# A change to a kernel

A Trainium2 kernel in raw Bass. Each change is traced through the code before it is run; then its result is given, and at the end why.

## The inputs

From the reference program:

~~~python
D_MODEL = 1024
BATCH = 1
SEQ = 512
DEPTH = 2
DEC_BATCH = 8
DEC_SEQ = 8
PAST_LEN = 256
PAGE_SIZE = 128
N_HEADS_A = 8
HEAD_DIM_A = 64
WIDTH_A = N_HEADS_A * HEAD_DIM_A
Q_BLOCK = 128
WIDTH_B = 512
N_BLOCKS_B = 8
BLOCK_B = WIDTH_B // N_BLOCKS_B
CONV_B = 4
LRU_C = 8.0
WIDTH_C = 512
CONV_C = 3
N_BRANCH = 3
FFN_HIDDEN = 2816
RMS_EPS = 1e-6
IN_SIZES = (WIDTH_A, WIDTH_A, WIDTH_A, N_HEADS_A, WIDTH_B, WIDTH_B, WIDTH_C, WIDTH_C, WIDTH_C, N_BRANCH * D_MODEL)
N_IN = 3 * WIDTH_A + N_HEADS_A + 2 * WIDTH_B + 3 * WIDTH_C + N_BRANCH * D_MODEL
N_MIX = WIDTH_A + WIDTH_B + WIDTH_C
kernel_name = 'fox_rglru_shortconv_macaron_step'
~~~

The reference program's inputs, by name, type and shape:

~~~text
x_prompt: float32 [1, 512, 1024]
x_sample: float32 [8, 8, 1024]
cache_k: float32 [20, 2, 128, 8, 64]
cache_v: float32 [20, 2, 128, 8, 64]
cache_logf: float32 [20, 2, 128, 8]
state_lru_h: float32 [8, 2, 512]
state_lru_conv: float32 [8, 2, 3, 512]
state_sc_conv: float32 [8, 2, 2, 512]
page_table: int32 [8, 2]
ffn1_norm: float32 [2, 1024]
ffn1_w_in: float32 [2, 1024, 5632]
ffn1_w_out: float32 [2, 2816, 1024]
mix_norm: float32 [2, 1024]
w_in: float32 [2, 1024, 7176]
b_forget: float32 [2, 8]
q_norm: float32 [2, 64]
k_norm: float32 [2, 64]
lru_conv_w: float32 [2, 4, 512]
lru_conv_b: float32 [2, 512]
lru_wa: float32 [2, 8, 64, 64]
lru_ba: float32 [2, 512]
lru_wx: float32 [2, 8, 64, 64]
lru_bx: float32 [2, 512]
lru_lambda: float32 [2, 512]
sc_conv_w: float32 [2, 3, 512]
w_branch: float32 [2, 1536, 1024]
w_out: float32 [2, 1024, 1024]
ffn2_norm: float32 [2, 1024]
ffn2_w_in: float32 [2, 1024, 5632]
ffn2_w_out: float32 [2, 2816, 1024]
~~~

## The kernel

This version passes the check below. Parts that the changes do not touch are left out, as marked.

~~~python
from contextlib import ExitStack
import concourse.bass as bass
import numpy as np
from concourse import mybir
F32 = mybir.dt.float32
F32R = mybir.dt.float32r
BF16 = mybir.dt.bfloat16
I32 = mybir.dt.int32
ALU = mybir.AluOpType
ACT = mybir.ActivationFunctionType
AX = mybir.AxisListType
P = 128
D = 1024
KD = D // P
DEPTH = 2
SEQ = 512
QB = SEQ // P
SB, ST = 8, 8
NS = SB * ST
N = SEQ + NS
HF = N // 2
H, HD = 8, 64
PAIRS = H // 2
WID = 512
FFN = 2816
EPS = 1e-6
PAGE = 128
NPG = 2
PAST = NPG * PAGE
N_IN = 3 * WID + H + 2 * WID + 3 * WID + 3 * D
COL_Q, COL_K, COL_V, COL_F = 0, WID, 2 * WID, 3 * WID
COL_BX = COL_F + H
COL_BY, COL_SB, COL_SC, COL_SX, COL_G = (COL_BX + WID * n for n in range(1, 6))
CONV_B, CONV_C = 4, 3
HB_, HC_ = CONV_B - 1, CONV_C - 1
STEP_B, STEP_C = HB_ + ST, HC_ + ST
UB, UC = HB_ + SEQ + SB * STEP_B, HC_ + SEQ + SB * STEP_C
XB, XCW = UB - HB_, UC - HC_
SB0, SC0 = HB_ + SEQ, HC_ + SEQ
R_CW, R_CB, R_BA, R_BX, R_LAM, R_SW, R_H0, R_CS, R_SS, NR = 0, 4, 5, 6, 7, 8, 11, 19, 43, 59
O_HP, O_CP, O_SP, O_HS, O_CS, O_SS, NO = 0, 1, 4, 6, 14, 38, 54
C_ID, C_ONE, C_BONE, C_IND, C_MREP, C_REP, C_SEL, C_M12 = 0, 128, 256, 384, 896, 960, 1088, 1104
C_KEEP = 1106
C_MD, C_MS = C_KEEP, C_KEEP + P
NCONST = C_KEEP + 2 * P
NEG = -1e30
F_W = 2 * H
class Stage:
    def __init__(self, plan, steps, units, tiles):
        assert steps == 1 or (units % 2 == 0 and tiles % 4 == 0)
        self.steps, self.units, self.tiles = steps, units, tiles
        self.first_unit, self.first_tile = plan["units"], plan["tiles"]
        plan["units"] += steps * units
        plan["tiles"] += steps * tiles
        self.plan = plan
    def slot(self, k):
        return (self.first_tile + k) % 4
    def turn(self, k, layer, step=0):
        whole = self.plan["layer_tiles"] // 4
        return layer * whole + step * (self.tiles // 4) + (self.plan["before"] + self.first_tile + k) // 4
    def unit(self, k, layer, step=0):
        return layer * self.plan["layer_units"] + step * self.units + self.first_unit + k
    def unit_slot(self, k):
        return (self.first_unit + k) % 2
AHEAD = 3
PRE_TILES = 12
# ... lines 67 to 69 left out
    def ffn(name):
        s[name + "norm"] = Stage(plan, 1, 0, 1)
        s[name] = []
        for pairs in (4, 4, 3):
            s[name].append((Stage(plan, pairs, 2, 4), Stage(plan, 2, 2, 4), 2 * pairs))
# ... lines 75 to 87 left out
def sequences(buf, first, step, at, n):
    return buf[:, first:first + SB * step].rearrange("p (s c) -> p s c", c=step)[:, :, at:at + n]
def one_each(buf, at):
    return buf[:, SB0:SB0 + SB * STEP_B].rearrange("p (s c) -> p s c", c=STEP_B)[:, :, at]
def build(nc, t_in, t_out):
    S, plan = make_plan()
    with ExitStack() as ctx:
        ctx.enter_context(nc.allow_non_contiguous_dma(reason="one value per partition: forget biases"))
        def sem(name):
            return ctx.enter_context(nc.semaphore(name))
        def sb(name, shape, dt=F32, where=ctx):
            return where.enter_context(nc.sbuf_tensor(name, shape, dt))
        ps = [ctx.enter_context(nc.psum_tensor(f"ps{i}", [P, 2, 512], F32)) for i in range(4)]
        x = sb("x", [P, KD, N])
        hh = sb("hh", [P, KD, N], F32R)
        hl = sb("hl", [P, KD, N], F32R)
        wraw = sb("wraw", [P, 2, KD * 256])
        whi = sb("whi", [P, 2, KD * P], F32R)
        wlo = sb("wlo", [P, 2, KD * P], F32R)
# ... lines 107 to 112 left out
        gain = sb("gain", [P, 26])
# ... lines 114 to 118 left out
        eps = sb("eps", [P, 2])
# ... lines 120 to 125 left out
        tmp = [sb(f"tmp{i}", [P, UB + 1]) for i in range(7)]
        ident = const[:, C_ID:C_ID + P]
        ones = const[:, C_ONE:C_ONE + P]
        bones = const[:, C_BONE:C_BONE + P]
# ... lines 130 to 143 left out
                kv = sb("kv", [P, SB * NPG, P], F32, m2)
                kpt = sb("kpt", [P, SB * PAST], F32, m2)
                prob = [sb(f"prob{i}", [P, 10 * P], F32, m2) for i in range(2)]
                probt = sb("probt", [P, 10 * P], F32, m2)
                probs = sb("probs", [P, 3 * P], F32, m2)
                probst = sb("probst", [P, 3 * P], F32, m2)
                qp = sb("qp", [P, N], F32, m2)
                kp = sb("kp", [P, N], F32, m2)
# ... lines 152 to 160 left out
                vp = sb("vp", [P, 5, P], F32, m2)
# ... lines 162 to 176 left out
        filled = [sem(f"filled{i}") for i in range(4)]
        freed = [sem(f"freed{i}") for i in range(4)]
# ... lines 179 to 189 left out
        qk_squared, qk_ready = sem("qk_squared"), sem("qk_ready")
        conv_in, xc_ready = sem("conv_in"), sem("xc_ready")
        max_ready, exp_ready, prob_ready = sem("max_ready"), sem("exp_ready"), sem("prob_ready")
        pv_done, vp_ready = sem("pv_done"), sem("vp_ready")
        gates_ready, root_in, root_ready = sem("gates_ready"), sem("root_in"), sem("root_ready")
        f_ready = sem("f_ready")
        oh_ready, o_ready = sem("oh_ready"), sem("o_ready")
        merged_ready, mh_ready, m_ready = sem("merged_ready"), sem("mh_ready"), sem("m_ready")
        y_stored = sem("y_stored")
        def wait_apart(eng, what, value):
            if not isinstance(value, int):
                value = eng.snap(value)
                eng.compute_val(value)
            eng.wait_ge(pre_done, 1)
            eng.wait_ge(what, value)
        def cols(k):
            return ps[k][:, :, 0:HF]
        def two(ap):
            return ap.rearrange("p (b n) -> p b n", b=2)
        def raw_tile(u, j, rowwise=False):
            if rowwise:
                return wraw[:, u, j * 4 * P:(j + 1) * 4 * P].rearrange("p (k c) -> p k c", c=P)
            return wraw[:, u, :].rearrange("p (k c) -> p k c", c=256)[:, :, j * P:(j + 1) * P]
        def split_tile(buf, j, rowwise=False):
            n = 4 if rowwise else KD
            return buf[:, j, 0:n * P].rearrange("p (k c) -> p k c", c=P)
        def ahead(st, k):
            k2 = k + 2
            rowwise = st is S["pair"] and k2 in (6, 7)
            return k2 // 2, k2 % 2, rowwise
        block = ctx.enter_context(nc.Block())
        @block.sync
        def _(sp):
# ... lines 223 to 243 left out
            def load(st, k, L, i, *parts):
                n = st.unit(k, L, i)
                u = st.unit_slot(k)
                sp.wait_ge(lo_ready, n * 2 - 2 + AHEAD)
                at = 0
                for name, k0, kc, c0, nc_ in parts:
                    src = t_in[name].rearrange("l (k p) n -> l p k n", p=P)[bass.ds(L, 1), :, k0:k0 + kc, bass.ds(c0, nc_)]
                    width = sum(q[4] for q in parts)
                    dst = wraw[:, u, 0:KD * width].rearrange("p (k c) -> p k c", c=width)[:, 0:kc, at:at + nc_]
                    sp.dma_start(dst, src.rearrange("l p k n -> p (l k) n")).then_inc(unit_loaded[u], 32 // len(parts))
                    at += nc_
            def ffn(name, L):
                w1, w2 = name + "_w_in", name + "_w_out"
                done = 0
                for st_in, st_out, kc in S[name]:
                    with sp.Fori(0, st_in.steps) as i:
                        load(st_in, 0, L, i, (w1, 0, KD, i * 256 + done * P, 256))
                        load(st_in, 1, L, i, (w1, 0, KD, i * 256 + (done * P + FFN), 256))
                    with sp.Fori(0, 2) as i:
                        for k in range(2):
                            load(st_out, k, L, i, (w2, done, kc, i * 512 + 256 * k, 256))
                    done += kc
            sp.wait_ge(pages_loaded, 16)
            with sp.Fori(0, DEPTH) as L:
# ... lines 268 to 277 left out
                for s in range(SB):
                    for g in range(NPG):
                        page = sp.value_load(pages[0:1, s * NPG + g:s * NPG + g + 1], min_val=0, max_val=t_in["cache_k"].shape[0] - 1)
                        src = t_in["cache_logf"][bass.ds(page, 1), bass.ds(L, 1), :, :].rearrange("a b t h -> (a b t) h")
                        sp.dma_start(lfp[:, g, s * H:(s + 1) * H], src).then_inc(lfp_loaded, 16)
                pr = S["pair"]
                with sp.Fori(0, PAIRS) as p:
                    def pages_of(name):
                        for s in range(SB):
                            for g in range(NPG):
                                page = sp.value_load(pages[0:1, s * NPG + g:s * NPG + g + 1], min_val=0, max_val=t_in["cache_k"].shape[0] - 1)
                                src = t_in[name].rearrange("a l t h d -> a l t (h d)")[bass.ds(page, 1), bass.ds(L, 1), :, bass.ds(p * P, P)]
                                sp.dma_start(kv[:, s * NPG + g, :], src.rearrange("a b t n -> (a b t) n")).then_inc(kv_loaded, 16)
                    load(pr, 0, L, p, ("w_in", 0, KD, p * P + COL_Q, P), ("w_in", 0, KD, p * P + COL_K, P))
                    load(pr, 1, L, p, ("w_in", 0, KD, p * P + COL_BX, P), ("w_in", 0, KD, p * P + COL_BY, P))
                    wait_apart(sp, filled[pr.slot(20)], pr.turn(20, L, p) - 5)
                    pages_of("cache_k")
                    load(pr, 2, L, p, ("w_in", 0, KD, p * P + COL_SC, P), ("w_in", 0, KD, p * P + COL_SX, P))
                    wait_apart(sp, filled[pr.slot(3)], pr.turn(3, L, p) + 1)
                    pages_of("cache_v")
                    load(pr, 3, L, p, ("w_in", 0, KD, p * P + COL_SB, P))
                    sp.wait_ge(filled[pr.slot(12)], pr.turn(12, L, p) + 1)
                    for j, name in enumerate(("lru_wa", "lru_wx")):
                        for e in range(2):
                            src = t_in[name][bass.ds(L, 1), bass.ds(p * 2 + e, 1), :, :].rearrange("a b i j -> (a b i) j")
                            sp.dma_start(wab[HD * e:HD * (e + 1), j, HD * e:HD * (e + 1)], src).then_inc(wab_loaded, 16)
                mg = S["merge"]
                with sp.Fori(0, mg.steps) as i:
# ... lines 306 to 328 left out
        def _(pe):
            def wait_psum(st, k, L, i=0):
                pe.wait_ge(freed[st.slot(k)], st.turn(k, L, i))
            def wait_weights(st, w, L, i=0):
                pe.wait_ge(lo_ready, st.unit(0, L, i) * 2 + (w + 1 + AHEAD))
            def project(slot, w, chunks, rhs_hi, rhs_lo, start=True, stop=True):
                for c, k in enumerate(chunks):
                    for half in range(2):
                        span = slice(half * HF, half * HF + HF)
                        out = ps[slot][:, half, 0:HF]
                        wh, wl = whi[:, w % 2, c * P:(c + 1) * P], wlo[:, w % 2, c * P:(c + 1) * P]
                        pe.matmul(out, wh, rhs_hi[:, k, span], start=(start and c == 0), stop=False)
                        pe.matmul(out, wh, rhs_lo[:, k, span], start=False, stop=False)
                        last = pe.matmul(out, wl, rhs_hi[:, k, span], start=False, stop=(stop and c == len(chunks) - 1))
                return last
            def plain(st, k, w, chunks, rhs_hi, rhs_lo, L, i=0):
                wait_weights(st, w, L, i)
                wait_psum(st, k, L, i)
                project(st.slot(k), w, chunks, rhs_hi, rhs_lo).then_inc(filled[st.slot(k)], 1)
            def norm(st, n, L):
                pe.wait_ge(sq_added, L * 24 + 8 * (n + 1))
                wait_psum(st, 0, L)
                for half in range(2):
                    last = pe.matmul(ps[st.slot(0)][:, half, 0:HF], ones, tmp[6][:, half * HF:half * HF + HF],
                                     start=True, stop=True)
                last.then_inc(filled[st.slot(0)], 1)
# ... lines 355 to 388 left out
            with pe.Fori(0, DEPTH) as L:
# ... lines 390 to 437 left out
                with pe.Fori(0, PAIRS) as p:
                    it = L * PAIRS + p
                    plain(pr, 0, 0, range(KD), hh, hl, L, p)
                    plain(pr, 1, 1, range(KD), hh, hl, L, p)
                    pe.wait_ge(kv_loaded, it * 512 + 256)
                    for k in (2, 3):
                        wait_psum(pr, k, L, p)
                        for g in range(8):
                            last = pe.transpose(ps[pr.slot(k)][:, g // 4, (g % 4) * P:(g % 4 + 1) * P], kv[:, (k - 2) * 8 + g, :], ident)
                        last.then_inc(filled[pr.slot(k)], 1)
                    for k in (4, 5):
                        pe.wait_ge(qk_squared, it * 2 + (k - 3))
                        wait_psum(pr, k, L, p)
                        for half in range(2):
                            last = pe.matmul(ps[pr.slot(k)][:, half, 0:HF], bones, tmp[k - 4][:, half * HF:half * HF + HF], start=True, stop=True)
                        last.then_inc(filled[pr.slot(k)], 1)
                    plain(pr, 6, 2, range(KD), hh, hl, L, p)
                    plain(pr, 7, 3, range(KD), hh, hl, L, p)
                    pe.wait_ge(qk_ready, it + 1)
                    for e in range(2):
                        for qb in range(QB):
# ... lines 459 to 468 left out
                            if qb % 2:
                                last.then_inc(filled[pr.slot(k)], 1)
                    wait_psum(pr, 12, L, p)
                    for k in (2, 3):
                        pe.wait_ge(freed[pr.slot(k)], pr.turn(k, L, p) + 1)
                    out = ps[pr.slot(12)][:, 0, :]
                    pe.matmul(out[:, 0:3 * P], lhss[:], rhss[:], start=True, stop=False, skip_group_check=True)
# ... lines 476 to 487 left out
                    plain(pr, 14, 5, range(KD), hh, hl, L, p)
                    pe.wait_ge(xc_ready, it + 1)
                    pe.wait_ge(wab_loaded, it * 64 + 64)
                    for k in (15, 16):
# ... lines 492 to 498 left out
                    def transposed(e, k0):
                        pe.wait_ge(prob_ready, it * 3 + (e + 1))
                        for kb in range(QB):
                            k = k0 + kb // 2
                            if kb % 2 == 0:
                                wait_psum(pr, k, L, p)
                            for qb in range(kb, QB):
                                last = pe.transpose(ps[pr.slot(k)][:, kb % 2, (qb - kb) * P:(qb - kb + 1) * P],
                                                    prob[e][:, offs[qb] + kb * P:offs[qb] + (kb + 1) * P], ident)
                            if kb % 2:
                                last.then_inc(filled[pr.slot(k)], 1)
                    def weighted(e):
                        k = 18 + 4 * e
                        pe.wait_ge(freed[pr.slot(k)], pr.turn(k, L, p) + 1)
                        for kb in range(QB):
                            last = pe.matmul(ps[pr.slot(20)][HD * e:HD * (e + 1), 0, kb * P:SEQ], vp[:, kb, HD * e:HD * (e + 1)],
                                             probt[:, koffs[kb]:koffs[kb] + (QB - kb) * P], start=(kb == 0), stop=(kb == QB - 1),
                                             skip_group_check=True)
                        if e == 0:
                            last.then_inc(pv_done, 1)
                    transposed(0, 17)
                    wait_weights(pr, 6, L, p)
                    wait_psum(pr, 19, L, p)
                    project(pr.slot(19), 6, range(4), hh, hl, stop=False)
                    wait_weights(pr, 7, L, p)
                    project(pr.slot(19), 7, range(4, KD), hh, hl, start=False).then_inc(filled[pr.slot(19)], 1)
                    pe.wait_ge(vp_ready, it + 1)
                    wait_psum(pr, 20, L, p)
                    weighted(0)
                    transposed(1, 21)
                    pe.wait_ge(prob_ready, it * 3 + 3)
                    wait_psum(pr, 23, L, p)
                    for c in range(3):
                        last = pe.transpose(ps[pr.slot(23)][:, 0, c * P:(c + 1) * P], probs[:, c * P:(c + 1) * P], ident)
                    last.then_inc(filled[pr.slot(23)], 1)
                    weighted(1)
                    pe.wait_ge(freed[pr.slot(23)], pr.turn(23, L, p) + 1)
                    pe.wait_ge(kv_loaded, it * 512 + 512)
                    out = ps[pr.slot(20)][:, 1, :]
                    pe.matmul(out[:, 0:P], vp[:, 4, :], probst[:, 2 * P:3 * P], start=True, stop=False, skip_group_check=True)
                    for s in range(SB):
                        rs = slice(16 * s, 16 * s + 16)
                        for g in range(NPG):
                            last = pe.matmul(out[:, rs], kv[:, s * NPG + g, :], probst[:, g * P + 16 * s:g * P + 16 * s + 16],
                                             start=False, stop=(s == SB - 1 and g == NPG - 1), skip_group_check=True)
                    last.then_inc(filled[pr.slot(20)], 1)
                st = S["state"]
                pe.wait_ge(f_ready, L + 1)
                wait_apart(pe, freed[st.slot(0)], st.turn(0, L))
# ... lines 548 to 578 left out
        def _(act):
            def wait_tile(st, k, L, i=0):
                act.wait_ge(filled[st.slot(k)], st.turn(k, L, i) + 1)
            def split_ahead(st, w, k, L, i=0):
                wait_tile(st, k, L, i)
                u, j, rowwise = ahead(st, w)
                base = st.first_unit + u
                slot = base % 2
                act.wait_ge(unit_loaded[slot], L * (plan["layer_units"] // 2 * 32) + i * (st.units // 2 * 32) + (base // 2 + 1) * 32)
                act.activation(split_tile(whi, j, rowwise), raw_tile(slot, j, rowwise), ACT.Copy).then_inc(hi_ready, 1)
            def norm(st, n, L):
                wait_tile(st, 0, L)
                act.activation(two(tmp[5][:, 0:N]), cols(st.slot(0)), ACT.Sqrt, bias=eps[:, 0:1]).then_inc(freed[st.slot(0)], 1)
                for c in range(KD):
                    act.wait_ge(hf_ready, L * 24 + (8 * n + c + 1))
                    act.activation(hh[:, c, :], tmp[c % 2][:, 0:N], ACT.Copy).then_inc(hh_ready, 1)
            def out_squares(st, q0, L):
                with act.Fori(0, 2) as i:
                    for k in range(4):
                        split_ahead(st, k, k, L, i)
                        if q0 is None:
                            continue
                        act.wait_ge(freed[st.slot(k)], st.turn(k, L, i) + 1)
                        act.wait_ge(sq_added, L * 24 + i * 4 + (q0 + k - 1))
                        xm = x[:, bass.ds(i * 4 + k, 1), :].rearrange("p a n -> p (a n)")
                        act.activation(tmp[2 + k % 2][:, 0:N], xm, ACT.Square).then_inc(sq_ready, 1)
            def ffn(name, n, L):
                norm(S[name + "norm"], n, L)
                for part, (st_in, st_out, kc) in enumerate(S[name]):
                    with act.Fori(0, st_in.steps) as i:
                        for k in range(4):
                            split_ahead(st_in, k, k, L, i)
                            if k < 2:
                                act.wait_ge(freed[st_in.slot(k + 2)], st_in.turn(k + 2, L, i))
                                act.activation(two(tmp[k][:, 0:N]), cols(st_in.slot(k)), ACT.Silu).then_inc(freed[st_in.slot(k)], 1)
                    out_squares(st_out, 8 * (n + 1) if part == 2 else None, L)
# ... lines 615 to 637 left out
            with act.Fori(0, DEPTH) as L:
# ... lines 639 to 660 left out
                with act.Fori(0, PAIRS) as p:
                    it = L * PAIRS + p
                    def free(k):
                        return freed[pr.slot(k)]
                    for k in (0, 1):
                        split_ahead(pr, k, k, L, p)
                        act.activation(two(tmp[k][:, 0:N]), cols(pr.slot(k)), ACT.Square).then_inc(qk_squared, 1)
                        act.activation(two((qp, kp)[k][:]), cols(pr.slot(k)), ACT.Copy).then_inc(free(k), 1)
                    for k in (2, 3):
                        wait_tile(pr, k, L, p)
                        act.activation(kpt[:, (k - 2) * 1024:(k - 1) * 1024], ps[pr.slot(k)][:, :, :].rearrange("p b n -> p (b n)"), ACT.Copy)\
                            .then_inc(free(k), 1)
                    for k in (4, 5):
                        wait_tile(pr, k, L, p)
                        act.activation(two(tmp[k - 4][:, 0:N]), cols(pr.slot(k)), ACT.Sqrt, bias=eps[:, 0:1]).then_inc(free(k), 1)
                    split_ahead(pr, 2, 6, L, p)
                    bx = ps[pr.slot(6)]
                    act.activation(tmp[2][:, HB_:HB_ + HF], bx[:, 0, 0:HF], ACT.Copy)
                    act.activation(tmp[2][:, HB_ + HF:HB_ + SEQ], bx[:, 1, 0:SEQ - HF], ACT.Copy)
                    smp = sequences(tmp[2], SB0, STEP_B, HB_, ST)
                    act.activation(smp, bx[:, 1, SEQ - HF:HF].rearrange("p (s t) -> p s t", t=ST), ACT.Copy).then_inc(free(6), 1)
                    split_ahead(pr, 3, 7, L, p)
                    gp = o[:, bass.ds(p + 4, 1), :].rearrange("p a (b n) -> p (a b) n", b=2)
                    act.activation(gp, cols(pr.slot(7)), ACT.Gelu_apprx_tanh).then_inc(free(7), 1)
                    for e in range(2):
                        act.wait_ge(max_ready, it * 3 + (e + 1))
                        for qb in range(QB):
                            k = 8 + 2 * e + qb // 2
# ... lines 689 to 692 left out
                            if qb % 2:
                                ins.then_inc(free(k), 1)
                    act.wait_ge(max_ready, it * 3 + 3)
                    act.activation(probs[:], ps[pr.slot(12)][:, 0, 0:3 * P], ACT.Exp, bias=small[:, 8:9], accum_out=small[:, 24:25])\
                        .then_inc(exp_ready, 1)
                    act.activation(kout[:, 4, :], ps[pr.slot(12)][:, 0, 3 * P:4 * P], ACT.Copy)
                    act.activation(kout[:, 0:4, :].rearrange("p b n -> p (b n)"), ps[pr.slot(12)][:, 1, :], ACT.Copy).then_inc(free(12), 1)
                    split_ahead(pr, 4, 13, L, p)
                    act.activation(two(tmp[5][:, 0:N]), cols(pr.slot(13)), ACT.Copy).then_inc(free(13), 1)
# ... lines 702 to 711 left out
                    act.activation(tmp[4][:, 0:XB], tmp[0][:, 0:XB], ACT.Square).then_inc(gates_ready, 1)
                    def copy_pt(k0):
                        for kb in range(QB):
                            k = k0 + kb // 2
                            if kb % 2 == 0:
                                wait_tile(pr, k, L, p)
                            w = (QB - kb) * P
                            off = (0, 4 * P, 7 * P, 9 * P)[kb]
                            ins = act.activation(probt[:, off:off + w], ps[pr.slot(k)][:, kb % 2, 0:w], ACT.Copy)
                            if kb == 1:
                                ins.then_inc(free(k), 1)
                        ins.then_inc(free(k0 + 1), 1)
                    copy_pt(17)
                    act.wait_ge(root_in, it + 1)
                    act.activation(tmp[5][:, 0:XB], tmp[5][:, 0:XB], ACT.Sqrt, bias=eps[:, 1:2]).then_inc(root_ready, 1)
                    split_ahead(pr, 6, 19, L, p)
                    split_ahead(pr, 7, 19, L, p)
                    act.wait_ge(pv_done, it + 1)
                    copy_pt(21)
                    wait_tile(pr, 23, L, p)
                    act.activation(probst[:], ps[pr.slot(23)][:, 0, 0:3 * P], ACT.Copy).then_inc(free(23), 1)
                    wait_tile(pr, 20, L, p)
                    op = o[:, bass.ds(p, 1), :].rearrange("p a n -> p (a n)")
                    act.activation(op[:, 0:SEQ], ps[pr.slot(20)][:, 0, :], ACT.Copy)
                    for e in range(2):
                        hs = slice(HD * e, HD * (e + 1))
                        src = ps[pr.slot(20)][hs, 1, 0:P].rearrange("p (s c) -> p s c", c=16)[:, :, ST * e:ST * (e + 1)]
                        dst = o[hs, bass.ds(p, 1), SEQ:N].rearrange("p a (s t) -> p (a s) t", t=ST)
                        ins = act.activation(dst, src, ACT.Copy)
                    ins.then_inc(free(20), 1)
                    act.wait_ge(k_stored, it * 32 + 32)
                st = S["state"]
                wait_tile(st, 0, L)
                act.wait_ge(f_ready, L + 1)
                for c in range(12):
                    act.activation(oh[:, c, :], o[:, c, :], ACT.Copy).then_inc(oh_ready, 1)
                act.activation(frow[:, :], ps[st.slot(0)][0:NO, 0, :], ACT.Copy).then_inc(freed[st.slot(0)], 1)
                mg = S["merge"]
                with act.Fori(0, mg.steps) as i:
                    for b in range(3):
                        for j in range(4):
                            k = 4 * b + j
                            split_ahead(mg, k, k, L, i)
                            if j < 2:
                                if b:
                                    act.wait_ge(freed[mg.slot(k - 2)], mg.turn(k - 2, L, i) + 1)
                                else:
                                    act.wait_ge(freed[mg.slot(k + 10)], mg.turn(k + 10, L, i) - 2)
                                act.activation(two(tmp[j][:, 0:N]), cols(mg.slot(k)), ACT.Sigmoid).then_inc(freed[mg.slot(k)], 1)
                act.wait_ge(merged_ready, L + 1)
                for c in range(KD):
# ... lines 763 to 778 left out
        def _(dve):
            def wait_tile(st, k, L, i=0):
                dve.wait_ge(filled[st.slot(k)], st.turn(k, L, i) + 1)
            def split_ahead(st, w, L, i=0):
                u, j, rowwise = ahead(st, w)
                slot = (st.first_unit + u) % 2
                dve.wait_ge(hi_ready, st.unit(0, L, i) * 2 + (w + 3))
                dve.tensor_tensor(split_tile(wlo, j, rowwise), raw_tile(slot, j, rowwise), split_tile(whi, j, rowwise).bitcast(F32),
                                  ALU.subtract).then_inc(lo_ready, 1)
# ... lines 788 to 791 left out
                def scaled(c):
                    dve.scalar_tensor_tensor(out=tmp[c % 2][:, 0:N], in0=x[:, c, :], scalar=gain[:, 8 * n + c:8 * n + c + 1],
                                             in1=tmp[4][:, 0:N], op0=ALU.mult, op1=ALU.mult).then_inc(hf_ready, 1)
# ... lines 795 to 801 left out
            def update(st, L, half):
                with dve.Fori(0, 2) as i:
                    for k in range(4):
                        split_ahead(st, k, L, i)
                        wait_tile(st, k, L, i)
                        xm = x[:, bass.ds(i * 4 + k, 1), :].rearrange("p a (b n) -> p (a b) n", b=2)
                        dve.scalar_tensor_tensor(out=xm, in0=cols(st.slot(k)), scalar=half, in1=xm, op0=ALU.mult, op1=ALU.add)\
                            .then_inc(freed[st.slot(k)], 1)
# ... lines 810 to 876 left out
            with dve.Fori(0, DEPTH) as L:
# ... lines 878 to 940 left out
                with dve.Fori(0, PAIRS) as p:
                    it = L * PAIRS + p
                    def free(k):
                        return freed[pr.slot(k)]
                    split_ahead(pr, 0, L, p)
# ... lines 946 to 952 left out
                    dve.tensor_tensor(lhss[NS:P, :].rearrange("p (a q) -> p a q", q=ST),
                                      const[NS:P, bass.ds(p * P + C_IND, P)].rearrange("p (a q) -> p a q", q=ST),
                                      cs[NS:P, PAST:PAST + ST].rearrange("p (a q) -> p a q", a=1).to_broadcast([NS, 16, ST]), ALU.mult)
                    for k, dst in ((4, qp), (5, kp)):
                        dve.wait_ge(free(k - 4), pr.turn(k - 4, L, p) + 1)
                        dve.wait_ge(free(k), pr.turn(k, L, p) + 1)
                        t = tmp[k - 4][:, 0:N]
                        dve.reciprocal(t, t)
                        dve.drain()
                        dve.scalar_tensor_tensor(out=dst[:], in0=dst[:], scalar=gain[:, 20 + k:21 + k], in1=t, op0=ALU.mult, op1=ALU.mult)
                    dve.drain()
                    for par in range(2):
                        for e in range(2):
# ... lines 966 to 968 left out
                            ins = dve.tensor_copy(dst, src)
                    ins.then_inc(qk_ready, 1)
                    def taps(out, u, n, w0, kw, bias):
                        if bias is None:
                            dve.tensor_scalar(out[:, 0:n], u[:, 0:n], prow[:, w0:w0 + 1], None, ALU.mult)
                        else:
                            dve.tensor_scalar(out[:, 0:n], u[:, 0:n], prow[:, w0:w0 + 1], prow[:, bias:bias + 1], ALU.mult, ALU.add)
                        for j in range(1, kw):
                            dve.drain()
                            ins = dve.scalar_tensor_tensor(out=out[:, 0:n], in0=u[:, j:j + n], scalar=prow[:, w0 + j:w0 + j + 1],
                                                           in1=out[:, 0:n], op0=ALU.mult, op1=ALU.add)
                        return ins
                    split_ahead(pr, 2, L, p)
                    dve.wait_ge(free(6), pr.turn(6, L, p) + 1)
                    u = tmp[2]
                    dve.memset(u[:, 0:HB_], 0.0)
                    dve.tensor_copy(sequences(u, SB0, STEP_B, 0, HB_), prow[:, R_CS:R_CS + SB * HB_].rearrange("p (s r) -> p s r", r=HB_))
# ... lines 986 to 1032 left out
                    A, I_, R_, T_, XC_ = tmp[0], tmp[1], tmp[4], tmp[5], tmp[3]
                    dve.wait_ge(gates_ready, it + 1)
                    dve.scalar_tensor_tensor(out=T_[:, 0:XB], in0=R_[:, 0:XB], scalar=1.0, in1=T_[:, 0:XB], op0=ALU.add, op1=ALU.mult)\
                        .then_inc(root_in, 1)
                    dve.tensor_tensor(I_[:, 0:XB], I_[:, 0:XB], XC_[:, 0:XB], ALU.mult)
                    dve.drain()
                    dve.wait_ge(root_ready, it + 1)
                    dve.tensor_tensor(I_[:, 0:XB], I_[:, 0:XB], T_[:, 0:XB], ALU.mult)
                    dve.tensor_tensor(small[:, 48:56], one_each(A, 0), prow[:, R_H0:R_H0 + SB], ALU.mult)
# ... lines 1042 to 1044 left out
                    dve.drain()
                    dve.tensor_tensor_scan(R_[:, 0:XB], A[:, 0:XB], I_[:, 0:XB], 0.0, ALU.mult, ALU.add)
                    dve.drain()
                    dve.wait_ge(free(7), pr.turn(7, L, p) + 1)
                    og = o[:, bass.ds(p + 4, 1), :].rearrange("p a n -> p (a n)")
                    dve.tensor_tensor(og[:, 0:SEQ], R_[:, 0:SEQ], og[:, 0:SEQ], ALU.mult)
                    ogs = o[:, bass.ds(p + 4, 1), SEQ:N].rearrange("p a (s t) -> p (a s) t", t=ST)
                    dve.tensor_tensor(ogs, sequences(R_, SB0, STEP_B, 0, ST), ogs, ALU.mult)
                    dve.tensor_copy(fcol[:, O_HP:O_HP + 1], R_[:, SEQ - 1:SEQ])
                    dve.tensor_copy(fcol[:, O_HS:O_HS + SB], one_each(R_, ST - 1))
                    split_ahead(pr, 6, L, p)
                    split_ahead(pr, 7, L, p)
                    wait_tile(pr, 19, L, p)
                    sbp = ps[pr.slot(19)]
                    oc = o[:, bass.ds(p + 8, 1), :].rearrange("p a n -> p (a n)")
                    dve.tensor_tensor(oc[:, 0:HF], uc[:, 0:HF], sbp[:, 0, 0:HF], ALU.mult)
                    dve.tensor_tensor(oc[:, HF:SEQ], uc[:, HF:SEQ], sbp[:, 1, 0:SEQ - HF], ALU.mult)
                    ocs = o[:, bass.ds(p + 8, 1), SEQ:N].rearrange("p a (s t) -> p (a s) t", t=ST)
                    dve.tensor_tensor(ocs, sequences(uc, SC0, STEP_C, 0, ST), sbp[:, 1, SEQ - HF:HF].rearrange("p (s t) -> p s t", t=ST), ALU.mult).then_inc(free(19), 1)
                    dve.drain()
                    dve.tensor_copy(fout[:, bass.ds(p, 1), :].rearrange("p a n -> p (a n)"), fcol[:])
                    dve.drain()
# ... lines 1067 to 1097 left out
            def add_squares(base):
                for m in range(KD):
                    if m == 0:
                        wait_apart(pool, sq_ready, base + (m + 1))
                        pool.tensor_copy(tmp[6][:, 0:N], tmp[2][:, 0:N]).then_inc(sq_added, 1)
                    else:
                        pool.drain()
                        pool.wait_ge(sq_ready, base + (m + 1))
                        pool.tensor_tensor(tmp[6][:, 0:N], tmp[6][:, 0:N], tmp[2 + m % 2][:, 0:N], ALU.add).then_inc(sq_added, 1)
# ... lines 1107 to 1169 left out
_OUTS = [
# ... lines 1171 to 1176 left out
def kernel(**inputs):
# ... lines 1178 to 1184 left out
    t_in = {name[3:]: nc.dram_tensor(name, a.shape, _mybir.dt.from_np(a.dtype), kind="ExternalInput").ap()
            for name, a in arrays.items()}
    t_out = {name: nc.dram_tensor(f"out_{name}", shape, _mybir.dt.float32, kind="ExternalOutput").ap()
# ... lines 1188 to 1192 left out
~~~

## The check

Each version is built for the chip and then run in the instruction-level simulator with its race detector on. The run must end, and the outputs must be finite and agree with the reference within bounds. A version can fail by a data race, a semaphore race, a deadlock, NaN or inf, wrong values, a read of memory that it has not written, or a refusal by the build. The simulator fills memory that was never written with NaN and refuses most reads of bytes that still belong to an earlier tile. The race detector takes semaphore waits and drains, with what follows from them, as order. Queue order serves between TensorE's matmuls and transposes, except in the row-tile case below; on another engine it does not order a compute instruction's write after an earlier compute instruction's read, whatever the distance. It also counts as data races, when nothing orders them, two engines on one PSUM bank and 32-partition quadrant, reads included; two matmuls from different row tiles of one tiling mode into one bank and quadrant; and two Pool instructions in which different Q7 cores both read or both write the same 16 partitions, the cores being counted from each operand's start partition. A wait on an engine's compute instruction covers its earlier compute instructions. Most reads of SBUF or PSUM bytes last written under another tensor's name are refused, padding included.

## Change 1, to the kernel above

~~~diff
--- before.py
+++ after.py
@@ -290,10 +290,10 @@
                                 sp.dma_start(kv[:, s * NPG + g, :], src.rearrange("a b t n -> (a b t) n")).then_inc(kv_loaded, 16)
                     load(pr, 0, L, p, ("w_in", 0, KD, p * P + COL_Q, P), ("w_in", 0, KD, p * P + COL_K, P))
                     load(pr, 1, L, p, ("w_in", 0, KD, p * P + COL_BX, P), ("w_in", 0, KD, p * P + COL_BY, P))
-                    wait_apart(sp, filled[pr.slot(20)], pr.turn(20, L, p) - 5)
+                    wait_apart(sp, filled[pr.slot(21)], pr.turn(21, L, p) - 5)
                     pages_of("cache_k")
                     load(pr, 2, L, p, ("w_in", 0, KD, p * P + COL_SC, P), ("w_in", 0, KD, p * P + COL_SX, P))
-                    wait_apart(sp, filled[pr.slot(3)], pr.turn(3, L, p) + 1)
+                    wait_apart(sp, filled[pr.slot(7)], pr.turn(7, L, p) + 1)
                     pages_of("cache_v")
                     load(pr, 3, L, p, ("w_in", 0, KD, p * P + COL_SB, P))
                     sp.wait_ge(filled[pr.slot(12)], pr.turn(12, L, p) + 1)
@@ -333,13 +333,11 @@
                 pe.wait_ge(lo_ready, st.unit(0, L, i) * 2 + (w + 1 + AHEAD))
             def project(slot, w, chunks, rhs_hi, rhs_lo, start=True, stop=True):
                 for c, k in enumerate(chunks):
-                    for half in range(2):
-                        span = slice(half * HF, half * HF + HF)
-                        out = ps[slot][:, half, 0:HF]
-                        wh, wl = whi[:, w % 2, c * P:(c + 1) * P], wlo[:, w % 2, c * P:(c + 1) * P]
-                        pe.matmul(out, wh, rhs_hi[:, k, span], start=(start and c == 0), stop=False)
-                        pe.matmul(out, wh, rhs_lo[:, k, span], start=False, stop=False)
-                        last = pe.matmul(out, wl, rhs_hi[:, k, span], start=False, stop=(stop and c == len(chunks) - 1))
+                    wh, wl = whi[:, w % 2, c * P:(c + 1) * P], wlo[:, w % 2, c * P:(c + 1) * P]
+                    for n, (weights, rhs) in enumerate(((wh, rhs_hi), (wh, rhs_lo), (wl, rhs_hi))):
+                        for half in range(2):
+                            last = pe.matmul(ps[slot][:, half, 0:HF], weights, rhs[:, k, half * HF:(half + 1) * HF],
+                                             start=(start and c == 0 and n == 0), stop=(stop and c == len(chunks) - 1 and n == 2))
                 return last
             def plain(st, k, w, chunks, rhs_hi, rhs_lo, L, i=0):
                 wait_weights(st, w, L, i)
@@ -439,20 +437,20 @@
                     it = L * PAIRS + p
                     plain(pr, 0, 0, range(KD), hh, hl, L, p)
                     plain(pr, 1, 1, range(KD), hh, hl, L, p)
+                    plain(pr, 2, 2, range(KD), hh, hl, L, p)
+                    for k in (3, 4):
+                        pe.wait_ge(qk_squared, it * 2 + (k - 2))
+                        wait_psum(pr, k, L, p)
+                        for half in range(2):
+                            last = pe.matmul(ps[pr.slot(k)][:, half, 0:HF], bones, tmp[k - 3][:, half * HF:half * HF + HF], start=True, stop=True)
+                        last.then_inc(filled[pr.slot(k)], 1)
+                    plain(pr, 5, 3, range(KD), hh, hl, L, p)
                     pe.wait_ge(kv_loaded, it * 512 + 256)
-                    for k in (2, 3):
+                    for k in (6, 7):
                         wait_psum(pr, k, L, p)
                         for g in range(8):
-                            last = pe.transpose(ps[pr.slot(k)][:, g // 4, (g % 4) * P:(g % 4 + 1) * P], kv[:, (k - 2) * 8 + g, :], ident)
+                            last = pe.transpose(ps[pr.slot(k)][:, g // 4, (g % 4) * P:(g % 4 + 1) * P], kv[:, (k - 6) * 8 + g, :], ident)
                         last.then_inc(filled[pr.slot(k)], 1)
-                    for k in (4, 5):
-                        pe.wait_ge(qk_squared, it * 2 + (k - 3))
-                        wait_psum(pr, k, L, p)
-                        for half in range(2):
-                            last = pe.matmul(ps[pr.slot(k)][:, half, 0:HF], bones, tmp[k - 4][:, half * HF:half * HF + HF], start=True, stop=True)
-                        last.then_inc(filled[pr.slot(k)], 1)
-                    plain(pr, 6, 2, range(KD), hh, hl, L, p)
-                    plain(pr, 7, 3, range(KD), hh, hl, L, p)
                     pe.wait_ge(qk_ready, it + 1)
                     for e in range(2):
                         for qb in range(QB):
@@ -469,7 +467,7 @@
                             if qb % 2:
                                 last.then_inc(filled[pr.slot(k)], 1)
                     wait_psum(pr, 12, L, p)
-                    for k in (2, 3):
+                    for k in (6, 7):
                         pe.wait_ge(freed[pr.slot(k)], pr.turn(k, L, p) + 1)
                     out = ps[pr.slot(12)][:, 0, :]
                     pe.matmul(out[:, 0:3 * P], lhss[:], rhss[:], start=True, stop=False, skip_group_check=True)
@@ -508,40 +506,38 @@
                             if kb % 2:
                                 last.then_inc(filled[pr.slot(k)], 1)
                     def weighted(e):
-                        k = 18 + 4 * e
+                        k = (18, 23)[e]
                         pe.wait_ge(freed[pr.slot(k)], pr.turn(k, L, p) + 1)
                         for kb in range(QB):
-                            last = pe.matmul(ps[pr.slot(20)][HD * e:HD * (e + 1), 0, kb * P:SEQ], vp[:, kb, HD * e:HD * (e + 1)],
+                            last = pe.matmul(ps[pr.slot(21)][HD * e:HD * (e + 1), 0, kb * P:SEQ], vp[:, kb, HD * e:HD * (e + 1)],
                                              probt[:, koffs[kb]:koffs[kb] + (QB - kb) * P], start=(kb == 0), stop=(kb == QB - 1),
                                              skip_group_check=True)
-                        if e == 0:
-                            last.then_inc(pv_done, 1)
+                        return last
                     transposed(0, 17)
+                    pe.wait_ge(prob_ready, it * 3 + 3)
+                    wait_psum(pr, 19, L, p)
+                    for c in range(3):
+                        last = pe.transpose(ps[pr.slot(19)][:, 0, c * P:(c + 1) * P], probs[:, c * P:(c + 1) * P], ident)
+                    last.then_inc(filled[pr.slot(19)], 1)
                     wait_weights(pr, 6, L, p)
-                    wait_psum(pr, 19, L, p)
-                    project(pr.slot(19), 6, range(4), hh, hl, stop=False)
+                    wait_psum(pr, 20, L, p)
+                    project(pr.slot(20), 6, range(4), hh, hl, stop=False)
                     wait_weights(pr, 7, L, p)
-                    project(pr.slot(19), 7, range(4, KD), hh, hl, start=False).then_inc(filled[pr.slot(19)], 1)
+                    project(pr.slot(20), 7, range(4, KD), hh, hl, start=False).then_inc(filled[pr.slot(20)], 1)
                     pe.wait_ge(vp_ready, it + 1)
-                    wait_psum(pr, 20, L, p)
-                    weighted(0)
-                    transposed(1, 21)
-                    pe.wait_ge(prob_ready, it * 3 + 3)
-                    wait_psum(pr, 23, L, p)
-                    for c in range(3):
-                        last = pe.transpose(ps[pr.slot(23)][:, 0, c * P:(c + 1) * P], probs[:, c * P:(c + 1) * P], ident)
-                    last.then_inc(filled[pr.slot(23)], 1)
-                    weighted(1)
-                    pe.wait_ge(freed[pr.slot(23)], pr.turn(23, L, p) + 1)
+                    wait_psum(pr, 21, L, p)
+                    weighted(0).then_inc(pv_done, 1)
+                    transposed(1, 22)
+                    pe.wait_ge(freed[pr.slot(19)], pr.turn(19, L, p) + 1)
                     pe.wait_ge(kv_loaded, it * 512 + 512)
-                    out = ps[pr.slot(20)][:, 1, :]
+                    out = ps[pr.slot(21)][:, 1, :]
                     pe.matmul(out[:, 0:P], vp[:, 4, :], probst[:, 2 * P:3 * P], start=True, stop=False, skip_group_check=True)
                     for s in range(SB):
                         rs = slice(16 * s, 16 * s + 16)
                         for g in range(NPG):
-                            last = pe.matmul(out[:, rs], kv[:, s * NPG + g, :], probst[:, g * P + 16 * s:g * P + 16 * s + 16],
-                                             start=False, stop=(s == SB - 1 and g == NPG - 1), skip_group_check=True)
-                    last.then_inc(filled[pr.slot(20)], 1)
+                            pe.matmul(out[:, rs], kv[:, s * NPG + g, :], probst[:, g * P + 16 * s:g * P + 16 * s + 16],
+                                      start=False, stop=(s == SB - 1 and g == NPG - 1), skip_group_check=True)
+                    weighted(1).then_inc(filled[pr.slot(21)], 1)
                 st = S["state"]
                 pe.wait_ge(f_ready, L + 1)
                 wait_apart(pe, freed[st.slot(0)], st.turn(0, L))
@@ -666,22 +662,22 @@
                         split_ahead(pr, k, k, L, p)
                         act.activation(two(tmp[k][:, 0:N]), cols(pr.slot(k)), ACT.Square).then_inc(qk_squared, 1)
                         act.activation(two((qp, kp)[k][:]), cols(pr.slot(k)), ACT.Copy).then_inc(free(k), 1)
-                    for k in (2, 3):
-                        wait_tile(pr, k, L, p)
-                        act.activation(kpt[:, (k - 2) * 1024:(k - 1) * 1024], ps[pr.slot(k)][:, :, :].rearrange("p b n -> p (b n)"), ACT.Copy)\
-                            .then_inc(free(k), 1)
-                    for k in (4, 5):
-                        wait_tile(pr, k, L, p)
-                        act.activation(two(tmp[k - 4][:, 0:N]), cols(pr.slot(k)), ACT.Sqrt, bias=eps[:, 0:1]).then_inc(free(k), 1)
-                    split_ahead(pr, 2, 6, L, p)
-                    bx = ps[pr.slot(6)]
+                    split_ahead(pr, 2, 2, L, p)
+                    bx = ps[pr.slot(2)]
                     act.activation(tmp[2][:, HB_:HB_ + HF], bx[:, 0, 0:HF], ACT.Copy)
                     act.activation(tmp[2][:, HB_ + HF:HB_ + SEQ], bx[:, 1, 0:SEQ - HF], ACT.Copy)
                     smp = sequences(tmp[2], SB0, STEP_B, HB_, ST)
-                    act.activation(smp, bx[:, 1, SEQ - HF:HF].rearrange("p (s t) -> p s t", t=ST), ACT.Copy).then_inc(free(6), 1)
-                    split_ahead(pr, 3, 7, L, p)
+                    act.activation(smp, bx[:, 1, SEQ - HF:HF].rearrange("p (s t) -> p s t", t=ST), ACT.Copy).then_inc(free(2), 1)
+                    for k in (3, 4):
+                        wait_tile(pr, k, L, p)
+                        act.activation(two(tmp[k - 3][:, 0:N]), cols(pr.slot(k)), ACT.Sqrt, bias=eps[:, 0:1]).then_inc(free(k), 1)
+                    split_ahead(pr, 3, 5, L, p)
                     gp = o[:, bass.ds(p + 4, 1), :].rearrange("p a (b n) -> p (a b) n", b=2)
-                    act.activation(gp, cols(pr.slot(7)), ACT.Gelu_apprx_tanh).then_inc(free(7), 1)
+                    act.activation(gp, cols(pr.slot(5)), ACT.Gelu_apprx_tanh).then_inc(free(5), 1)
+                    for k in (6, 7):
+                        wait_tile(pr, k, L, p)
+                        act.activation(kpt[:, (k - 6) * 1024:(k - 5) * 1024], ps[pr.slot(k)][:, :, :].rearrange("p b n -> p (b n)"), ACT.Copy)\
+                            .then_inc(free(k), 1)
                     for e in range(2):
                         act.wait_ge(max_ready, it * 3 + (e + 1))
                         for qb in range(QB):
@@ -724,25 +720,26 @@
                     copy_pt(17)
                     act.wait_ge(root_in, it + 1)
                     act.activation(tmp[5][:, 0:XB], tmp[5][:, 0:XB], ACT.Sqrt, bias=eps[:, 1:2]).then_inc(root_ready, 1)
-                    split_ahead(pr, 6, 19, L, p)
-                    split_ahead(pr, 7, 19, L, p)
+                    wait_tile(pr, 19, L, p)
+                    act.activation(probst[:], ps[pr.slot(19)][:, 0, 0:3 * P], ACT.Copy).then_inc(free(19), 1)
+                    split_ahead(pr, 6, 20, L, p)
+                    split_ahead(pr, 7, 20, L, p)
                     act.wait_ge(pv_done, it + 1)
-                    copy_pt(21)
-                    wait_tile(pr, 23, L, p)
-                    act.activation(probst[:], ps[pr.slot(23)][:, 0, 0:3 * P], ACT.Copy).then_inc(free(23), 1)
-                    wait_tile(pr, 20, L, p)
+                    copy_pt(22)
+                    wait_tile(pr, 21, L, p)
                     op = o[:, bass.ds(p, 1), :].rearrange("p a n -> p (a n)")
-                    act.activation(op[:, 0:SEQ], ps[pr.slot(20)][:, 0, :], ACT.Copy)
+                    act.activation(op[:, 0:SEQ], ps[pr.slot(21)][:, 0, :], ACT.Copy)
                     for e in range(2):
                         hs = slice(HD * e, HD * (e + 1))
-                        src = ps[pr.slot(20)][hs, 1, 0:P].rearrange("p (s c) -> p s c", c=16)[:, :, ST * e:ST * (e + 1)]
+                        src = ps[pr.slot(21)][hs, 1, 0:P].rearrange("p (s c) -> p s c", c=16)[:, :, ST * e:ST * (e + 1)]
                         dst = o[hs, bass.ds(p, 1), SEQ:N].rearrange("p a (s t) -> p (a s) t", t=ST)
                         ins = act.activation(dst, src, ACT.Copy)
-                    ins.then_inc(free(20), 1)
+                    ins.then_inc(free(21), 1)
                     act.wait_ge(k_stored, it * 32 + 32)
                 st = S["state"]
                 wait_tile(st, 0, L)
                 act.wait_ge(f_ready, L + 1)
+                act.drain()
                 for c in range(12):
                     act.activation(oh[:, c, :], o[:, c, :], ACT.Copy).then_inc(oh_ready, 1)
                 act.activation(frow[:, :], ps[st.slot(0)][0:NO, 0, :], ACT.Copy).then_inc(freed[st.slot(0)], 1)
@@ -953,13 +950,13 @@
                     dve.tensor_tensor(lhss[NS:P, :].rearrange("p (a q) -> p a q", q=ST),
                                       const[NS:P, bass.ds(p * P + C_IND, P)].rearrange("p (a q) -> p a q", q=ST),
                                       cs[NS:P, PAST:PAST + ST].rearrange("p (a q) -> p a q", a=1).to_broadcast([NS, 16, ST]), ALU.mult)
-                    for k, dst in ((4, qp), (5, kp)):
-                        dve.wait_ge(free(k - 4), pr.turn(k - 4, L, p) + 1)
+                    for k, dst in ((3, qp), (4, kp)):
+                        dve.wait_ge(free(k - 3), pr.turn(k - 3, L, p) + 1)
                         dve.wait_ge(free(k), pr.turn(k, L, p) + 1)
-                        t = tmp[k - 4][:, 0:N]
+                        t = tmp[k - 3][:, 0:N]
                         dve.reciprocal(t, t)
                         dve.drain()
-                        dve.scalar_tensor_tensor(out=dst[:], in0=dst[:], scalar=gain[:, 20 + k:21 + k], in1=t, op0=ALU.mult, op1=ALU.mult)
+                        dve.scalar_tensor_tensor(out=dst[:], in0=dst[:], scalar=gain[:, 21 + k:22 + k], in1=t, op0=ALU.mult, op1=ALU.mult)
                     dve.drain()
                     for par in range(2):
                         for e in range(2):
@@ -979,7 +976,7 @@
                                                            in1=out[:, 0:n], op0=ALU.mult, op1=ALU.add)
                         return ins
                     split_ahead(pr, 2, L, p)
-                    dve.wait_ge(free(6), pr.turn(6, L, p) + 1)
+                    dve.wait_ge(free(2), pr.turn(2, L, p) + 1)
                     u = tmp[2]
                     dve.memset(u[:, 0:HB_], 0.0)
                     dve.tensor_copy(sequences(u, SB0, STEP_B, 0, HB_), prow[:, R_CS:R_CS + SB * HB_].rearrange("p (s r) -> p s r", r=HB_))
@@ -1045,7 +1042,7 @@
                     dve.drain()
                     dve.tensor_tensor_scan(R_[:, 0:XB], A[:, 0:XB], I_[:, 0:XB], 0.0, ALU.mult, ALU.add)
                     dve.drain()
-                    dve.wait_ge(free(7), pr.turn(7, L, p) + 1)
+                    dve.wait_ge(free(5), pr.turn(5, L, p) + 1)
                     og = o[:, bass.ds(p + 4, 1), :].rearrange("p a n -> p (a n)")
                     dve.tensor_tensor(og[:, 0:SEQ], R_[:, 0:SEQ], og[:, 0:SEQ], ALU.mult)
                     ogs = o[:, bass.ds(p + 4, 1), SEQ:N].rearrange("p a (s t) -> p (a s) t", t=ST)
@@ -1054,13 +1051,13 @@
                     dve.tensor_copy(fcol[:, O_HS:O_HS + SB], one_each(R_, ST - 1))
                     split_ahead(pr, 6, L, p)
                     split_ahead(pr, 7, L, p)
-                    wait_tile(pr, 19, L, p)
-                    sbp = ps[pr.slot(19)]
+                    wait_tile(pr, 20, L, p)
+                    sbp = ps[pr.slot(20)]
                     oc = o[:, bass.ds(p + 8, 1), :].rearrange("p a n -> p (a n)")
                     dve.tensor_tensor(oc[:, 0:HF], uc[:, 0:HF], sbp[:, 0, 0:HF], ALU.mult)
                     dve.tensor_tensor(oc[:, HF:SEQ], uc[:, HF:SEQ], sbp[:, 1, 0:SEQ - HF], ALU.mult)
                     ocs = o[:, bass.ds(p + 8, 1), SEQ:N].rearrange("p a (s t) -> p (a s) t", t=ST)
-                    dve.tensor_tensor(ocs, sequences(uc, SC0, STEP_C, 0, ST), sbp[:, 1, SEQ - HF:HF].rearrange("p (s t) -> p s t", t=ST), ALU.mult).then_inc(free(19), 1)
+                    dve.tensor_tensor(ocs, sequences(uc, SC0, STEP_C, 0, ST), sbp[:, 1, SEQ - HF:HF].rearrange("p (s t) -> p s t", t=ST), ALU.mult).then_inc(free(20), 1)
                     dve.drain()
                     dve.tensor_copy(fout[:, bass.ds(p, 1), :].rearrange("p a n -> p (a n)"), fcol[:])
                     dve.drain()
~~~

### Trace

1. Inventory, in diff order.
- sp: the cache_k wait moves from tile 20 to 21; the cache_v wait from 3 to 7.
- `project`: halves become the inner loop.
- PE: BX becomes tile 2, norms 3 and 4, BY 5, cache transposes 6 and 7.
- PE before tile 12: waits name 6 and 7.
- PE tail: probs transposes become tile 19, SB tile 20, output tile 21, second transposed prob tiles 22 and 23; `weighted(1)` comes last.
- ACT: the same renumbering; the kpt copies move after Gelu, the probst copy moves before the split of 6; `act.drain()` is added after the pairs.
- DVE: tile numbers, the gain index and `free(20)`.

2. sp wait for cache_k. A pair has 24 tiles, so a slot gains 6 turns. Tile 21 of the previous pair fills at `turn(21) - 6 + 1 = turn(21) - 5`. That fill now sits on the last matmul of `weighted(1)`, issued after the kv matmuls. The Trainium skill's TensorE page says matmuls complete in program order, so every kv read is covered. At p = 0 the value names tile -3, before the pair stage, whose fill needs none of these pages. Cache_v waits for `turn(7) + 1`, the last of the kv transposes, so its overwrite is safe as well.

3. Could sp and PE block each other? sp issues load 0, load 1, cache_k, load 2, then waits for tile 7. Tiles 2 and 5 use w = 2 and 3, both in unit 1. ACT `split_ahead(pr, 2, 2)` makes w = 4 and needs unit 2, whose load precedes the tile 7 wait. `split_ahead(pr, 3, 5)` makes w = 5 from that same unit. Unit 3 is first needed for w = 6 at tile 13. `load` of unit n waits for `2n + 1`, which for unit 2 asks only for w = 0 and 1. No cycle forms there.

4. `project`. For c = 0, n = 0 both halves have start true. `ps[slot][:, half, :]` has 512 fp32 per half, thus one bank each, so neither start clears the other's bits. For c = 7, n = 2 both halves stop, and the returned matmul is the last one. With the split call of tile 20, the first part has c = 0 start and no stop; the second has no start and stops at its c = 3. Each element still receives the three products per chunk.

5. Weight buffers. w = 4 overwrites `whi[:, 0]`, last read by w = 2. ACT waits for tile 2, the w = 2 projection. w = 5 overwrites buffer 1 after tile 5, the w = 3 projection. The splits of the unit after unit 3 wait for tile 20, the w = 6 and 7 projection. DVE's wlo writes follow `hi_ready`. The counts keep their order because the splits keep theirs.

6. Does ACT's earlier write to tmp[2] meet an older reader? ACT waits for tile 2; PE waited for w = 2 in `lo_ready`, which DVE gives in `split_ahead(pr, 0, L, p)` of this iteration. This covers all DVE work before it, including the reads of `uc` whichever buffer it names. Pool lines are left out; old tile 6 had the same w = 2 dependency.

7. The norm tiles. Tile 3 waits `it*2 + 1` and tile 4 `it*2 + 2`, reading tmp[0] and tmp[1]. ACT writes the roots after tiles 3 and 4. DVE waits for `free(0)`, `free(3)` and the gain column is 24; then `free(1)`, `free(4)` and column 25. Old values were 20+4 and 20+5, the same. DVE then waits for `free(2)` before touching tmp[2], and `free(5)` before multiplying the Gelu result.

8. Tiles 6 and 7: ACT copies `(k-6)*1024` to `(k-5)*1024`, namely 0:1024 and 1024:2048 of kpt. The next reader, tile 12, waits for both frees at turn + 1. The overwrite of kpt in the next pair follows tile 6's fill, later than the old tile 12 on PE. Slots 6 and 7 are needed again by 10 and 11, whose frees ACT gives before waiting on `max_ready`.

9. Tail by slot. Relative slots: tile 19 is 3, 20 is 0, 21 is 1, 22 is 2, 23 is 3. Tile 19 waits for 15, 20 for 16, 21 for 17, 22 for 18, 23 for 19. ACT frees 17 and 18 in `copy_pt(17)`, 19 with probst. `weighted(0)` waits for 18; ACT waits `pv_done` before `copy_pt(22)` overwrites probt; `weighted(1)` waits for 23. Tile 21 is freed once, after all ACT reads, and its slot is next claimed by the following tile 1. DVE frees 20, claimed by tile 0 next. Every slot still receives six fills and six frees.

10. PSUM groups in tile 21. `weighted(0)` writes partitions 0:64 of bank 0, `weighted(1)` 64:128 of bank 0, different quadrants, so its start clears nothing of the first. Both contract over 128 partitions, thus one row tiling. The cache output is in bank 1, with its own start. ACT reads either bank only after the final fill. During `transposed(1, 22)` ACT touches other slots. probst is ready by the wait on `freed[pr.slot(19)]`.

11. Can the tail deadlock? ACT waits for tiles 17 and 18, `root_in`, then tile 19; DVE gives `root_in` before waiting `root_ready`; DVE then waits for tile 20. PE now waits `prob_ready` at `it*3 + 3` before tiles 19 and 20. If that increment stood after DVE's wait for tile 20, a cycle would form. Its line is left out. No printed DVE line between `gates_ready` and tile 20 gives it, and ACT gives its source, `exp_ready`, before tile 13. Nothing printed shows a cycle.

12. Lost orderings. Next tile 0 formerly depended on ACT's free of 20, now on DVE's free, which follows the scan and all reads of tmp[0], tmp[1] and uc. ACT's new squares into tmp[0] and tmp[1] are therefore ordered after DVE. The state tile also uses relative slot 0, so its fill no longer proves ACT's last writes of `o` complete. ACT then reads `o[:, c, :]` for c = 0..3, its own writes. The added `act.drain()` comes between them and closes this read-after-write. Chunks 4 to 11 come from DVE through `f_ready`.

13. vp is now read last by `weighted(1)`. Its writer is left out, so its wait cannot be checked; PE's reads still end before the fill of tile 21 and before next tile 0. The probs transposes read probs after `prob_ready` 3, and next pair's Exp follows tile 12 of that pair, later on PE.

14. Weighing. No printed access is unordered and no count is off. The riskiest new access is ACT's read of `o` after the slot rotation, closed by `act.drain()`; next is the early tmp[2] write, closed by `lo_ready` through tile 2. The residual risk is the unseen place of `prob_ready` 3 and of the vp writer. The forecast is a pass.

Verdict before the run: it passes the check (chance of passing: 82 in 100).

### Result

The version passed the check.

## Why change 1 passed

A near version failed with a data race:

~~~text
RaceCondition: Single-core race (core 0)
READ(o) without proper synchronization with prior op WRITE(o) which is Activation instruction #357, but this READ is only synchronized with Activation instructions through #356.
Prior Instruction I-6913 : ACT Activation out=[dt.float32@o_set:R[Activation_tmp_6911][[6912, 128], [1, 512]]] in=[dt.float32@ps3_set:[[1024, 128], [1, 512]], 0, 1, 0] func=ActivationFunctionType.Copy 
Current Instruction I-6942 : ACT Activation out=[dt.float32r@oh_set+1728:[[6912, 128], [1, 576]]] in=[dt.float32@o_set+1728:[[6912, 128], [1, 576]], 0, 1, 0] func=ActivationFunctionType.Copy  update:S[oh_ready]++1
~~~

From that version to this one:

~~~diff
--- before.py
+++ after.py
@@ -740,4 +740,5 @@
                 wait_tile(st, 0, L)
                 act.wait_ge(f_ready, L + 1)
+                act.drain()
                 for c in range(12):
                     act.activation(oh[:, c, :], o[:, c, :], ACT.Copy).then_inc(oh_ready, 1)
~~~

The easiest place to break is ACT's cast of its own output, `act.activation(oh[:, c, :], o[:, c, :], ACT.Copy)`. Before the change, ACT's last copy into `o` gave `free(20)`. The state tile uses that same slot, since the pair stage has 4 × 24 = 96 tiles and 20 is a multiple of 4. PE filled the state tile only after that free, so ACT's `wait_tile(st, 0, L)` also proved its own writes finished.

After the change DVE frees tile 20, and ACT's final copies give `free(21)`, one slot over. The state fill no longer covers them. `act.drain()` restores the order.

The near version lacks only that line. Its message names a `WRITE(o)` of 512 columns from `ps3_set`, which fits `act.activation(op[:, 0:SEQ], ps[pr.slot(21)][:, 0, :], ACT.Copy)`. It also names a read at `o_set+1728`, and 1728 = 3 × 576, so this is chunk c = 3, which the last pair writes. The read was synchronized only through #356, the write being #357.

The deciding rule comes from the message and the check: issue order on ACT does not order this read after the write, while a drain does. The Trainium skill's VectorE page likewise reports a stale ScalarE accumulator when used as the next scale. This exact pair on a chip: not run.

The trace in hindsight. The forecast was right. Step 12 decided it: it saw that the state tile "no longer proves ACT's last writes of `o` complete" and closed this with `act.drain()`, the exact line the near version lacks. Step 11 rested on the left-out `prob_ready` increment and step 13 on the left-out writer of `vp`; the pass settles both for the simulator. Step 12's claim that chunks 4 to 11 are covered "through `f_ready`" also rests on an increment not printed; the pass shows no race there.

To carry over. When PSUM tiles are renumbered so that another engine frees a slot, check which reads of an engine's own SBUF writes were ordered only through that slot's free and refill, and whether a drain or a wait now covers them.
